# Hybrid block with gated convolution, gated attention heads and embedding gate

A Trainium2 kernel in Tile, and a series of changes to it. Each change is traced through the code, then its result is given.

The kernel normalises 512 rows of `x`, transposes them into `hn_hi` and `hn_lo`, and forms its projections as three matmuls per product (`mm3`) on operands split into a high and a low part. Weights stream through the four-slot `wraw` pool and are split mainly by ScalarE and VectorE into `wsplit` tiles, while TensorE accumulates in the PSUM pools `ps_mm` and `ps_x`. Post-processing is written as Python generators: `step` and `tick` advance each one by a stage between groups of matmuls, so the order of ticks fixes the order in which the compute engines receive their instructions. Four heads and a gated convolution feed a merge, an output projection, an embedding gate and a final norm that is stored row block by row block. The framework derives semaphores from the reads and writes of tiles, and a tile of a tag takes a slot once an earlier tile's accesses are done.

## The inputs

The reference program's inputs, by name, type and shape:

~~~text
x: float32 [1, 512, 1024]
p: float32 [1, 1, 512, 256]
g_mix: float32 [1, 1024]
w_in: float32 [1, 1024, 14344]
conv_w: float32 [1, 3, 1024]
conv_b: float32 [1, 1024]
w_a_out: float32 [1, 1024, 1024]
b_gates: float32 [1, 8]
g_head: float32 [1, 2048]
w_b_out: float32 [1, 2048, 1024]
w_o: float32 [1, 1024, 1024]
g_ple: float32 [1, 1024]
w_ple_gate: float32 [1, 1024, 1024]
w_ple: float32 [1, 256, 1024]
g_final: float32 [1024]
~~~

## The kernel

This version passes the check below. Parts that the changes do not touch are left out, as marked.

~~~python
from collections import deque
from contextlib import ExitStack
import concourse.bass as bass
import concourse.tile as tile
from concourse import mybir
from concourse.masks import make_identity
from concourse._compat import with_exitstack
F32 = mybir.dt.float32
F32R = mybir.dt.float32r
AF = mybir.ActivationFunctionType
ALU = mybir.AluOpType
P = 128
S = 512
NT = S // P
D = 1024
KT = D // P
PLE = 256
NH = 4
DK = 256
DV = 512
EPS = 1e-6
NEG = -1e30
LOW = 2.0 ** -32
XA, BA, CA, ZA = 0, 1024, 2048, 3072
Q, K, V, O, ZB = 4096, 5120, 6144, 8192, 10240
IG, GA, GB = 12288, 12296, 13320
HC = 4
HH = HC // 2
CW = 512
NRAW = 4
@with_exitstack
def hybrid_block(ctx, tc, x, p, g_mix, w_in, conv_w, conv_b, w_a_out, b_gates, g_head,
# ... lines 33 to 35 left out
    ET = mybir.EngineType
    ctx.enter_context(tc.manual_schedule(engines={ET.PE, ET.Activation, ET.DVE, ET.Pool}))
    const = ctx.enter_context(tc.tile_pool(name="const", bufs=1))
    wraw = ctx.enter_context(tc.tile_pool(name="wraw", bufs=NRAW))
    wsplit = ctx.enter_context(tc.tile_pool(name="wsplit", bufs=2))
    ps_mm = ctx.enter_context(tc.tile_pool(name="ps_mm", bufs=4, space=bass.MemoryType.PSUM))
    ps_x = ctx.enter_context(tc.tile_pool(name="ps_x", bufs=4, space=bass.MemoryType.PSUM))
    dram = ctx.enter_context(tc.tile_pool(name="dram", bufs=1, space=bass.MemoryType.DRAM))
    def open_pool(name, bufs=1, **kw):
        c = tc.tile_pool(name=name, bufs=bufs, reuse_waits="tile", **kw)
        return c, c.__enter__()
    def close(*cs):
        for c in cs:
            c.__exit__(None, None, None)
# ... lines 50 to 57 left out
    def chunk(view, k0, pieces):
        got, pos = [], 0
        for c, n in pieces:
            got.append((view[:, k0:k0 + HC, c:c + n], slice(0, HC), slice(pos, pos + n)))
            pos += n
        chunks.append(got)
        return len(chunks) - 1
    def block(view, pieces, halves=(0, HC)):
        for k0 in halves:
            operands.append((chunk(view, k0, pieces), []))
# ... lines 68 to 119 left out
    def load_raw(between=None):
        i = state["raw"]
        state["raw"] += 1
        raws[i] = spare[i] if i in spare else wraw.tile([P, HC, CW], F32, name=f"wraw{i}", tag="wraw")
        for src, ks, cs in chunks[i]:
            nc.sync.dma_start(raws[i][:, ks, cs], src)
            if between:
                between = between()
        if i in begun:
            active.append(begin_sum(i))
    def add_chunk(to, c, ks):
        for src, _, cs in chunks[c]:
            nc.gpsimd.dma_start(raws[to][:, ks, cs], src[:, ks, :], accum_op=ALU.add)
    def begin_sum(i):
        yield
        yield
        for h in range(2):
            add_chunk(i, begun[i], slice(HH * h, HH * h + HH))
    def load_free():
        while state["raw"] < len(chunks):
            i = state["raw"]
            if (spare[i] is None) if i in spare else (sum(c not in spare for c in raws) >= NRAW):
                break
            load_raw()
    def split_tiles(i, h):
        parts = [wsplit.tile([P, HH, CW], F32R, name=f"w{u}{i}{h}", tag=f"w{u}{h}", align_bytes=256)
                 for u in ("hi", "lo")]
        splits.setdefault(i, []).append(parts)
        return raws[operands[i][0]][:, HH * h:HH * h + HH, :], *parts
    def split_half(i, h, e_lo=None):
        t, hi, lo = split_tiles(i, h)
        act.activation(hi, t, AF.Copy)
        (e_lo or dve).tensor_tensor(lo, t, hi.bitcast(F32), ALU.subtract)
        ks = slice(HH * h, HH * h + HH)
        for to, c, eng in operands[i][1]:
            if eng is not None:
                eng.tensor_tensor(raws[to][:, ks, :], raws[to][:, ks, :], raws[c][:, ks, :], ALU.add)
            else:
                add_chunk(to, c, ks)
        if h == 1:
            done(i)
    def done(i):
        for c in [c for c in raws if last_use[c] == i]:
            del raws[c]
        load_free()
    def queue_split():
        i = state["split"]
        if i < len(operands):
            state["split"] = i + 1
            pieces.extend((i, h) for h in range(2))
    def next_operand(follow=True):
        i = state["use"]
        state["use"] += 1
# ... lines 173 to 178 left out
    def tick():
        new = [g for g in fresh if not next(g, True)]
        fresh.clear()
        if pieces:
            split_half(*pieces.popleft())
        active[:] = [g for g in active if not next(g, True)] + new
    def step(*some):
        tick()
        fresh.extend(g for g in some if g is not None)
    def drain():
        while active or fresh:
            tick()
    def mm3(ps, a, b, first, last, **kw):
        pe.matmul(ps, lhsT=a[0], rhs=b[0], start=first, stop=False, **kw)
        pe.matmul(ps, lhsT=a[0], rhs=b[1], start=False, stop=False, **kw)
        pe.matmul(ps, lhsT=a[1], rhs=b[0], start=False, stop=last, **kw)
    def cut(hi, lo, src, scale=None):
        if scale is None:
            act.activation(hi, src, AF.Copy)
            dve.tensor_tensor(lo, src, hi.bitcast(F32), ALU.subtract)
        else:
            act.activation(hi, src, AF.Copy, scale=scale)
            dve.scalar_tensor_tensor(lo, src, scale, hi.bitcast(F32), ALU.mult, ALU.subtract)
    def newton(e, a, r):
        dve.tensor_tensor(e, a, r, ALU.mult)
        dve.tensor_tensor(e, e, r, ALU.mult)
        dve.tensor_scalar(e, e, -0.5, 1.5, ALU.mult, ALU.add)
    ident = const.tile([P, P], F32, name="ident")
    make_identity(nc, ident)
    cmask = const.tile([P, P], F32, name="cmask")
# ... lines 209 to 211 left out
    mhalf = const.tile([P, NT], F32, name="mhalf")
    pool.memset(mhalf, -0.5)
    ones = const.tile([P, 1], F32, name="ones")
    dve.memset(ones, 1.0)
    c158 = const.tile([P, 1], F32, name="c158")
    dve.memset(c158, 1.875)
    ple_d = dram.tile([P, NT, D], F32, name="ple_d")
    mx_d = dram.tile([NH, S], F32, name="mx_d")
    yt_d = [dram.tile([P, 2, HC, H2], F32, name=f"yt_d{h}") for h in range(NH)]
    qk_d = {h: dram.tile([P, 4, S], F32, name=f"qk_d{h}") for h in (1, 3)}
    sg_d = [dram.tile([P, NT, CW], F32, name=f"sg_d{g}") for g in range(4)]
    z_d = {h: dram.tile([P, NT, DV], F32, name=f"z_d{h}") for h in (1, 3)}
    hn_ctx, hnp = open_pool("hn", side="right")
    hn_hi = hnp.tile([P, KT, S], F32R, name="hn_hi", align_bytes=256)
    hn_lo = hnp.tile([P, KT, S], F32R, name="hn_lo", align_bytes=256)
    hn = (hn_hi, hn_lo)
    hs_ctx, hsp = open_pool("hs", side="right")
    hs = {i: [hsp.tile([P, HC, H2], F32R, name=f"hs{i}{u}", align_bytes=256) for u in range(2)] for i in (1, 0, 3, 2)}
    tp_ctx, tp = open_pool("temps")
    def temp(tag, name=None, dt=F32):
        return tp.tile([P, S], dt, name=name or tag, tag=tag, bufs={"c": 3}.get(tag, 2))
    order = ["ma", "mb"]
    def bank(m, tag=None):
        return ps_mm.tile([P, S], F32, name="mm", tag=tag or order[m // 2], bufs=2)
    def block_fm(post=None):
        pss = [None] * 4
        for c in range(2):
            w = next_operand()
            for m in range(4):
# ... lines 241 to 245 left out
                step(post(m, pss[m]) if c == 1 else None)
    def strassen(lhs, sink, fm=False, groups=1, place=None, at_once=False):
        acc, bb, cc, sn, sv = ([None, None] for _ in range(5))
        def product(j, banks, tag, task):
# ... lines 250 to 265 left out
        def snap(to, i, tag, src, scale):
            to[i] = temp(tag)
            act.activation(to[i], src, AF.Copy, scale=scale)
        def out(u, v, op, n, t):
            c = place(n, t) if place else temp("c")
            dve.tensor_tensor(c, u, v, op)
            return c
        def t1(i):
            snap(sn, i, "s", acc[i], 1.0)
            yield
        def t2(i):
            c = out(sn[i], bb[i], ALU.add, 0, i)
            yield
            yield from sink(0, i, c)
        def t3(i):
            snap(sv, i, "v", cc[i], 1.0)
            yield
        def t5(i):
            snap(sn, i, "s", acc[i], -1.0)
            c = out(sn[i], cc[i], ALU.subtract, 1, i)
            yield
            yield from sink(1, i, c)
        def t6(i):
            snap(sn, i, "s", acc[i], -1.0)
            c = out(sn[i], sv[i], ALU.subtract, 1, 2 + i)
            if not at_once:
                yield
            yield from sink(1, 2 + i, c)
# ... lines 294 to 302 left out
    def sink_conv(c, zb, ya, last):
# ... lines 304 to 307 left out
        def turned():
            pts = [ps_x.tile([P, S], F32, name="ptu", tag="x") for _ in range(2)]
            for f in range(2):
                for t in range(NT):
                    pe.transpose(pts[f][:, t * P:(t + 1) * P], um[:, t, f * P:(f + 1) * P], ident)
            return pts
        def taps(f, pt):
            for j in (1, 0):
                to = v[:, f, 2 - j:]
                dve.scalar_tensor_tensor(to, pt[:, :S - 2 + j], w[f][j], to, ALU.mult, ALU.add)
        def gated(f):
            dve.tensor_tensor(v[:, f, :], v[:, f, :], g[:, f, :], ALU.mult)
        def high(f):
            act.activation(ya[0][:, c + f, :], v[:, f, :], AF.Copy)
        def rest(f):
            dve.tensor_tensor(ya[1][:, c + f, :], v[:, f, :], ya[0][:, c + f, :].bitcast(F32), ALU.subtract)
        def move(i, on_dve, of=blocks, to=g):
            k, q = divmod(i, P // B)
            src = of[k * B:(k + 1) * B].rearrange("p t (f q a) -> p t f q a", q=P // B, a=B)[:, :, :, q]
# ... lines 327 to 331 left out
        def first_tap(f, pt):
            act.activation(v[:, f, :], pt, AF.Identity, scale=w[f][2], bias=b[f])
        def after():
            yield
            late = not ya
            if late:
                ya.extend(hp.tile([P, KT, S], F32R, name=f"ya{i}", tag=t, align_bytes=256) for i, t in enumerate(("qk", "vv")))
# ... lines 339 to 361 left out
        def after_last():
# ... lines 363 to 368 left out
            for n_act, n_dve in ((7, 5), (7, 5), (4, 4)):
                for i in range(n_act + n_dve):
                    n, of, to = todo.popleft()
                    move(n, i >= n_act, of, to)
                if not todo:
                    for f in range(2):
                        first_tap(f, ut[:, f, :])
                yield
            for f in range(2):
                taps(f, ut[:, f, :])
            for some in (gated, high, rest):
                for f in range(2):
                    some(f)
                yield
        def product_of(t, x, y):
            dve.tensor_tensor(um[:, t, :], x, y, ALU.mult)
            if t == NT - 1:
                active.append(after_last() if last else after())
            yield
        def sink(n, t, src):
            if n == 0:
                if t < 2:
                    dve.tensor_tensor(um[:, t, :], src[:, :H2], src[:, H2:], ALU.mult)
                    return
                x = temp("c", "cx")[:, :H2]
                act.activation(x, src[:, :H2], AF.Copy)
                active.append(product_of(t, x, src[:, H2:]))
                yield
            elif t % 2:
                bs, zs = (zb[:, t - 1:t + 1, i * H2:(i + 1) * H2] for i in range(2))
                z = temp("e", "cz").rearrange("p (t f) -> p t f", t=2)
                act.activation(z, zs, AF.Sigmoid)
                dve.tensor_tensor(bs, bs, zs, ALU.mult)
# ... lines 402 to 405 left out
        return sink
    start_ctx, sp = open_pool("start")
    pin = sp.tile([P, NT, PLE], F32, name="pin", tag="hsf0", align_bytes=256)
    p_v = p[0, 0].rearrange("(t p) c -> p t c", p=P)
    state["raw"] = 1
    raws[0] = wraw.tile([P, HC, CW], F32, name="wraw0", tag="wraw")
    def load_ple(q, queue=nc.sync):
        src, ks, cs = chunks[0][q]
        queue.dma_start(raws[0][:, ks, cs], src)
    for i, queue in enumerate((nc.sync, nc.scalar)):
        queue.dma_start(pin[:, 2 * i:2 * i + 2, :], p_v[:, 2 * i:2 * i + 2, :])
    for q in range(2):
        load_ple(q)
    warm, *ptp = (ps_x.tile([P, S], F32, name="ptp", tag="x") for _ in range(3))
    zeros = [nc.const_aps.tensor(0.0, [P, n], F32).bitcast(F32R) for n in (P, S)]
    for _ in range(8):
        pe.matmul(warm, lhsT=zeros[0], rhs=zeros[1], start=True, stop=True)
    pT = [sp.tile([P, 2, S], F32R, name=f"pT{i}", tag="pT" if i else "hsf1", align_bytes=256) for i in range(2)]
    wg = sp.tile([P, KT, P], F32R, name="wg", align_bytes=256)
    prow = sp.tile([64, P], F32, name="prow")
    wg_raw = sp.tile([P, KT, 2 * NH], F32, name="wg_raw")
    bg = sp.tile([NH, 2], F32, name="bg")
    ss = sp.tile([P, NT], F32, name="ss")
    tmp = [sp.tile([P, NT], F32, name=f"rtmp{i}") for i in range(3)]
    ples = [temp(u, f"ple{i}") for i, u in enumerate("cccessvv")]
    xin = sp.tile([P, NT, D], F32, name="xin", tag="xin")
    hnf = sp.tile([P, KT, S], F32, name="hnf")
    sq = hnf[:, 0:2, :].rearrange("p k s -> p (k s)")
    x_v = x[0].rearrange("(t p) d -> p t d", p=P)
    for t in range(NT):
        nc.sync.dma_start(xin[:, t, :], x_v[:, t, :])
        if t % 2:
            load_ple(2 + t // 2)
    pool.memset(wg.bitcast(F32), 0.0)
    nc.sync.dma_start(prow[0:8, :], g_mix[0].rearrange("(c p) -> c p", p=P))
    nc.sync.dma_start(prow[8:32, :], conv_w[0].rearrange("j (c p) -> (j c) p", p=P))
    nc.sync.dma_start(prow[32:40, :], conv_b[0].rearrange("(c p) -> c p", p=P))
    nc.sync.dma_start(prow[40:56, :], g_head[0].rearrange("(c p) -> c p", p=P))
    nc.sync.dma_start(prow[56:64, :], g_ple[0].rearrange("(c p) -> c p", p=P))
    load_raw()
    nc.sync.dma_start(wg_raw, w_in_v[:, :, IG:IG + 2 * NH])
    nc.sync.dma_start(bg, b_gates[0].rearrange("(g h) -> h g", g=2))
    prm = const.tile([P, 64], F32, name="prm")
    gm = prm[:, 0:8]
    cw = prm[:, 8:32]
    cb = prm[:, 32:40]
    gh = prm[:, 40:56]
    gp = prm[:, 56:64]
    def turn_p(k):
        for t in range(NT):
            pe.transpose(ptp[k][:, t * P:(t + 1) * P], pin[:, t, k * P:(k + 1) * P], ident)
    def square_x(t):
        act.activation(sq, xin[:, t, :], AF.Square, accum_out=ss[:, t:t + 1])
    def power_x(t):
        dve.tensor_scalar(tmp[0][:, t:t + 1], ss[:, t:t + 1], 1.0 / D, EPS, ALU.mult, ALU.add)
        pool.tensor_tensor(tmp[1][:, t:t + 1], tmp[0][:, t:t + 1], mhalf[:, :1], ALU.pow)
    def newton_x(t):
        a, r, e = (u[:, t:t + 1] for u in tmp)
        dve.scalar_tensor_tensor(e, r, a, r, ALU.mult, ALU.mult)
        dve.tensor_scalar(e, e, -0.5, 1.5, ALU.mult, ALU.add)
    def scale_x(t, cs):
        dve.tensor_scalar(xin[:, t, cs], xin[:, t, cs], *(u[:, t:t + 1] for u in tmp[1:]), ALU.mult, ALU.mult)
    def turn_x(k, ts=range(NT), pt=None):
        if pt is None:
            pt = ps_x.tile([P, S], F32, name="pt", tag="x")
        for t in ts:
            pe.transpose(pt[:, t * P:(t + 1) * P], xin[:, t, k * P:(k + 1) * P], ident)
        return pt
    def cut_x(k, pt):
        cut(hn_hi[:, k, :], hn_lo[:, k, :], pt, gm[:, k:k + 1])
    def join_x(k):
        dve.tensor_tensor(hnf[:, k:k + 2, :], hn_hi[:, k:k + 2, :].bitcast(F32), hn_lo[:, k:k + 2, :].bitcast(F32), ALU.add)
    def keep_ple(t, n, on_dve=False):
        u, ps = ples[4 * n + t], pss[n, t]
        if on_dve:
            dve.tensor_copy(u, ps)
        else:
            act.activation(u, ps, AF.Copy)
    for h in range(2):
        split_tiles(0, h)
    def quarter(q):
        hi, lo = (u[:, q % HH, :] for u in splits[0][q // HH])
        return hi, lo, raws[0][:, q, :]
    def high(q):
        hi, _, raw = quarters[q]
        act.activation(hi, raw, AF.Copy)
    def low(hi, lo, src):
        dve.tensor_tensor(lo, src, hi.bitcast(F32), ALU.subtract)
    quarters = [quarter(q) for q in range(4)]
    whi, wlo = ([u[i] for u in quarters] for i in range(2))
    splits.pop(0)
    state["split"] = 2
    state["use"] = 1
    del raws[0]
    pss = {(0, t): bank(t) for t in range(NT)}
    PART = [(0, 0), (1, 0), (0, 1)]
    def ple_pass(n, k, i, ts=range(NT)):
        u, v = PART[i]
        for t in ts:
            pe.matmul(pss[n, t], lhsT=pT[u][:, k, t * P:(t + 1) * P], rhs=(whi, wlo)[v][2 * n + k],
                      start=(k, i) == (0, 0), stop=(k, i) == (1, 2))
    first, second = (0, 1), (2, 3)
    turn_p(0)
    dve.tensor_copy(pT[0][:, 0, :], ptp[0])
    high(0)
    low(pT[0][:, 0, :], pT[1][:, 0, :], ptp[0])
    low(*quarters[0])
    turn_p(1)
    high(1)
    low(*quarters[1])
    cut(pT[0][:, 1, :], pT[1][:, 1, :], ptp[1])
    for t in first:
        square_x(t)
    for i in range(3):
        ple_pass(0, 0, i)
    for t in range(NT):
        for i in range(3):
            ple_pass(0, 1, i, (t,))
    whole, front, back = slice(0, D), slice(0, CW), slice(CW, D)
    power_x(0)
    keep_ple(0, 0, True)
    high(2)
    newton_x(0)
    power_x(1)
    scale_x(0, whole)
    keep_ple(1, 0)
    keep_ple(2, 0)
    low(*quarters[2])
    newton_x(1)
    for cs in (front, back):
        scale_x(1, cs)
    for t in second:
        square_x(t)
    power_x(2)
    dve.tensor_copy(whi[3], quarters[3][2])
    power_x(3)
    keep_ple(3, 0)
    for t in second:
        newton_x(t)
        scale_x(t, front)
    pss.update({(1, t): ps_x.tile([P, S], F32, name="mmp", tag="x") for t in range(NT)})
    for i in range(3):
        ple_pass(1, 0, i)
    pts = [turn_x(k, first, bank(k)) for k in range(HC - 1)]
    pe.transpose(pts[2][:, H2:H2 + 64], prow, ident[:64, :64])
    for i in range(2):
        ple_pass(1, 1, i)
    pts.append(turn_x(HC - 1, first, bank(HC - 1)))
    dve.tensor_copy(prm, pts[2][:, H2:H2 + 64])
    low(*quarters[3])
    split_half(1, 0)
    for k in range(HC):
        turn_x(k, second, pts[k])
    ple_pass(1, 1, 2)
    for k in range(HC):
        if k == HC - 1:
            keep_ple(0, 1)
        cut_x(k, pts[k])
        if k == 1:
            for t in second:
                scale_x(t, back)
    for t in range(1, NT):
        keep_ple(t, 1)
    split_half(1, 1, pool)
    for g in range(2):
        src = wg_raw[:, :, g * NH:(g + 1) * NH]
        dve.tensor_copy(wg[:, :, 32 * g:32 * g + NH], src)
        dve.tensor_tensor(wg[:, :, 64 + 32 * g:64 + 32 * g + NH], src,
                          wg[:, :, 32 * g:32 * g + NH].bitcast(F32), ALU.subtract)
    for n in range(2):
        for t in range(NT):
            nc.sync.dma_start(ple_d[:, t, n * CW:(n + 1) * CW], ples[4 * n + t])
    load_free()
    pss = [bank(m) for m in range(4)]
    state["use"] = 2
    state["split"] = 3
    w = splits.pop(1)
    for h in range(2):
        for m in range(4):
            for kt in range(HH):
                mm3(pss[m], [u[:, kt, m * P:(m + 1) * P] for u in w[h]], [u[:, h * HH + kt, :] for u in hn],
                    h == 0 and kt == 0, False)
            if HC * h + m in range(1, HC + 1):
                k = HC * h + m + HC - 1
                cut_x(k, turn_x(k))
            if h and m % 2:
                split_half(2, m // 2)
            if m % 2:
                join_x(HC * h + m - 1)
    def left():
        a11, a12 = (hnf[:, c * HC:(c + 1) * HC, :H2] for c in range(2))
        a21, a22 = (hnf[:, c * HC:(c + 1) * HC, H2:] for c in range(2))
        hsf = [sp.tile([P, HC, H2], F32, name=f"hsf{i}", tag=f"hsf{i}", align_bytes=256) for i in range(2)]
        yield
        dve.tensor_tensor(hsf[0], a22, a21, ALU.subtract)
        dve.tensor_tensor(hsf[1], hsf[0], a11, ALU.add)
        yield
        dve.tensor_tensor(a12, hsf[1], a12, ALU.subtract)
        dve.tensor_tensor(a21, a11, a21, ALU.subtract)
        yield
        low = None
        for i, src, scale in ((0, hsf[0], 1.0), (3, a12, 1.0), (1, hsf[1], -1.0), (2, a21, 1.0)):
            act.activation(hs[i][0], src, AF.Copy, scale=scale)
            if low:
                dve.scalar_tensor_tensor(*low)
            low = (hs[i][1], src, scale, hs[i][0].bitcast(F32), ALU.mult, ALU.subtract)
            yield
        dve.scalar_tensor_tensor(*low)
    hq = [[u[:, c * HC:(c + 1) * HC, v * H2:(v + 1) * H2] for u in hn] for c, v in ((0, 0), (1, 0), (1, 1))]
    hn_lhs = [hq[0], hq[1], hs[0], hs[3], hs[1], hs[2], hq[2]]
    def keep_qk(m, ps, wait=None):
        u = temp("eevv"[m], "qk_s")
        act.activation(u, ps, AF.Copy)
        if wait is None:
            nc.gpsimd.dma_start(qk_d[1][:, m, :], u)
        else:
            wait.append(u)
        yield
    B = nc.vector.STREAM_SQUARE_SIZE
    rows32 = sp.tile([B, 8, S], F32, name="rows", tag="xin")
    rows = rows32[:NH]
    turned = sp.tile([B, 14, P], F32, name="turned")
    li, lf, la, u1, off, bcf, ul0f, mxf = (rows[:, i, :] for i in range(8))
    bc, ul0, mx, lfv = (u.rearrange("h (t l) -> h t l", l=P) for u in (bcf, ul0f, mxf, lf))
    PAIR = {(j, t): t * (t + 1) // 2 + j for t in range(NT) for j in range(t + 1)}
    ul = rows[:, 2:5, :].rearrange("h a b -> h (a b)").rearrange("h (n s) -> h n s", s=P)
    mrow = lf
    carry = const.tile([NH, NT], F32, name="carry")
    def gate_rows():
        pool.memset(rows32[:, 1:5, :], 0.0)
        for g, dst in enumerate((li, lf)):
            act.activation(dst, psg[64 + 32 * g:64 + 32 * g + NH, :], AF.Identity, bias=bg[:, g:g + 1])
        yield
        for g, dst in enumerate((li, lf)):
# ... lines 640 to 677 left out
    colsb = const.tile([P, 56], F32, name="colsb")
    enm = const.tile([P, NT, NH], F32, name="enm")
    cols = const.tile([P, 8, NT], F32, name="cols")
    w = next_operand()
    psg = ps_x.tile([P, S], F32, name="psg", tag="x")
# ... lines 683 to 692 left out
    def sink_gate(g):
        def sink(n, t, src):
            sg = temp("e", "sg") if n == 0 and t > 1 else src
            act.activation(sg, src, AF.Sigmoid)
            nc.gpsimd.dma_start(sg_d[g + n][:, t, :], sg)
            yield
        return sink
    qk_0 = []
    block_fm(lambda m, ps: keep_qk(m, ps, qk_0))
    drain()
    close(start_ctx)
    POFF = [0, 512, 896, 1152]
    T0 = [0, 128, 256, 384]
    def ptile(u, j, t):
        a = POFF[j] + (t - j) * P
        return u[:, a:a + P]
    def turning(h, half, place=None):
        both = hp.tile([P, 2, NT, DV], F32, name="yc", tag="vv", align_bytes=256)
        spare, blocks, spread = both[:, 0], both[:, 0], both[:, 1].rearrange("p t v -> p (t v)")
        n = NT
        if half:
            n = NT // 2
            blocks, spread = both[:, 1, :n], both[:, 1, n:].rearrange("p t v -> p (t v)")
        if place is not None:
            spread = place.rearrange("p t v -> p (t v)")
        spread = spread.rearrange("p (v s) -> p v s", v=HC)
        def turn(y, t):
            dve.transpose(blocks[:, t % n, :], y[:, t, :])
        def move(i, on_dve):
            b, q = divmod(i, P // B)
            src = blocks[b * B:(b + 1) * B].rearrange("p t (v q a) -> p t v q a", q=P // B, a=B)[:, :, :, q]
            dst = spread[q * B:(q + 1) * B].rearrange("p v (t b a) -> p t v b a", t=n, a=B)[:, :, :, b]
            if on_dve:
                dve.tensor_copy(dst, src)
            else:
                act.activation(dst, src, AF.Copy)
        def put(i, queue=nc.gpsimd):
            queue.dma_start(yt_d[h][:, i], spread if half else spread[:, :, i * H2:(i + 1) * H2])
        return turn, move, put, spare
    def moves(move, plan):
        todo = deque(range((P // B) ** 2))
        for n_act, n_dve in plan:
            for i in range(max(n_act, n_dve)):
                if i < n_act:
                    move(todo.popleft(), False)
                if i < n_dve:
                    move(todo.popleft(), True)
            yield
        assert not todo
    def finish(h, y, tools):
        turn, move, put, _ = tools or turning(h, False, m[:, :2, :] if h == NH - 1 else None)
        if h % 2 == 0:
            yield from moves(move, [(2, 0), (2, 0), (1, 0), (1, 0), (2, 0), (2, 0), (3, 0), (3, 0)])
            put(0)
            for t in (2, 3):
                turn(y, t)
                yield
            yield from moves(move, [(1, 2), (1, 2), (0, 2), (0, 2), (1, 2), (1, 2)])
            put(1, nc.scalar)
            return
        for _ in range(4):
            yield
        for ts in ((0,), (1,), (2,), (3,)) if h == 1 else ((0, 1), (), (2,), (3,)):
            for t in ts:
                turn(y, t)
            yield
        yield from moves(move, [(1, 1)] * 8 if h == 1 else [(2, 0), (2, 1), (1, 1), (1, 1), (1, 1), (2, 1), (1, 1)])
        for i in range(2):
            put(i, nc.scalar if h == 1 else nc.gpsimd)
    def qk_tile():
        both = hp.tile([P, 2, 4, S], F32R, name="qk", tag="qk", align_bytes=256)
        return [both[:, i] for i in range(2)]
    def recut(h, raw, qk):
        for _ in range(7):
            yield
        for m in range(4):
            nc.sync.dma_start(raw[:, m, :], qk_d[h][:, m, :])
        for _ in range(5):
            yield
# ... lines 772 to 778 left out
    def load_maxima(h):
        mxbs.append(hq2.tile([P, S], F32, name="mxb"))
        nc.scalar.dma_start(mxbs[0], mx_d[h].partition_broadcast(P))
    def scores(h, qk, pr, pp, done):
# ... lines 783 to 792 left out
        mxd = hq2.tile([P, NT, P], F32, name="mxd")
# ... lines 794 to 798 left out
        for k in range(NT + 3):
            if k < NT:
                t0 = min(T0[k], 256)
                sc[k] = ps_x.tile([P, S], F32, name="sc", tag="x")
# ... lines 803 to 838 left out
    def head(h, qk):
        vv = []
        def sink_qk(n, t, src):
# ... lines 842 to 848 left out
            if not qk:
                qk.extend(qk_tile())
            cut(*[u[:, fs, ps] for u in qk], src)
            yield
        if h == 2:
            strassen(hn_lhs, sink_qk, True)
        pr = [hq2.tile([P, 1280], F32R, name=f"pr{i}", align_bytes=256) for i in range(2)]
        pp = hq2.tile([P, 1280], F32, name="pp")
        gt = []
        def sink_vo(n, t, src):
            if n == 0:
                for _ in range(2 if t < 2 and h else 0):
                    yield
                if not vv:
                    both = hp.tile([P, 2, NT, DV], F32R, name="vv", tag="vv", align_bytes=256)
                    vv.extend(both[:, i] for i in range(2))
                act.activation(vv[0][:, t, :], src, AF.Copy)
                if t < 2:
                    yield
                dve.tensor_tensor(vv[1][:, t, :], src, vv[0][:, t, :].bitcast(F32), ALU.subtract)
            elif h % 2:
                so = temp("e", "so")
                act.activation(so, src, AF.Sigmoid)
                dve.tensor_tensor(gt[0][:, t, :], gt[0][:, t, :], so, ALU.mult)
# ... lines 873 to 875 left out
        def scored():
            both = hp.tile([P, 2, NT, DV], F32, name="gty", tag="qk", align_bytes=256)
            gt.extend(both[:, i] for i in range(2))
            if h % 2:
                nc.gpsimd.dma_start(gt[0], z_d[h])
        active.append(scores(h, qk, pr, pp, scored))
        strassen(hn_lhs, sink_vo)
        gt, y = gt
        def weighted_sum(t, ps):
            dve.tensor_scalar(y[:, t, :], ps, inv[:, t:t + 1], None, ALU.mult)
            junk = temp("e", "junk")
            act.activation(junk, y[:, t, :], AF.Square, accum_out=hss[:, t:t + 1])
            if (h, t) == (NH - 1, NT - 1):
                yield from rsqrt()
            yield
        for t in range(NT):
            ps = ps_x.tile([P, S], F32, name="pv", tag="x")
            for j in range(t + 1):
                mm3(ps, [ptile(u, j, t) for u in pr], [u[:, j, :] for u in vv], j == 0, j == t)
            step(weighted_sum(t, ps))
        def norm(t):
            dve.scalar_tensor_tensor(y[:, t, :], y[:, t, :], hr[:, t:t + 1], gt[:, t, :], ALU.mult, ALU.mult)
        def rsqrt():
            a, r, e = htmp
            dve.tensor_scalar(a, hss, 1.0 / DV, EPS, ALU.mult, ALU.add)
            pool.tensor_tensor(r, a, mhalf, ALU.pow)
            yield
            newton(e, a, r)
            dve.tensor_tensor(hr, r, e, ALU.mult)
            for t in range(NT) if h % 2 else ():
                norm(t)
                if t == 1:
                    yield
        def sink_z(n, t, src):
            sz = temp("e", "sz")
            act.activation(sz, src, AF.Sigmoid)
            if n == 1:
# ... lines 913 to 923 left out
            if t < 2:
                yield
                if not tools:
                    tools.extend(turning(h, True))
                tools[0](y, t)
                yield
        tools = []
        if h < NH - 1:
            active.append(rsqrt())
        if h % 2 == 0:
            strassen(hn_lhs, sink_z)
# ... lines 935 to 938 left out
    qks = [qk_tile()] + [[] for _ in range(3)]
    for h in range(NH):
        y, tools = head(h, qks[h])
        active.append(finish(h, y, tools))
        if h % 2 == 0:
            active.append(recut(h + 1, tools[3], qks[h + 1]))
            strassen(hn_lhs, sink_gate(h))
    close(hq_ctx)
    ya = []
    mp_ctx, mp = open_pool("merge")
    m = mp.tile([P, NT, D], F32, name="m", tag="m")
    cv_ctx, cvp = open_pool("conv")
    zb = cvp.tile([P, NT, S], F32, name="zb")
# ... lines 952 to 956 left out
    yf = {h: (wbp if h == 3 else yfp).tile([P, 2, HC, H2], F32, name=f"yf{h}", tag=f"yf{h}", align_bytes=256) for h in (0, 2, 1, 3)}
    for h in (0, 2, 1, 3):
        nc.gpsimd.dma_start(yf[h], yt_d[h])
    hsf = wbp.tile([P, 2, HC, H2], F32, name="yhs", tag="yhs", align_bytes=256)
    hsf = [hsf[:, g] for g in range(2)]
    units = {}
    def left_high(k):
# ... lines 964 to 966 left out
        both = wbp.tile([P, 2, HC, H2], F32R, name=f"l{k}", tag=f"ring{k % 3}", align_bytes=256)
# ... lines 968 to 971 left out
    def scale_head(h):
        for v in range(HC):
            act.activation(yf[h][:, :, v, :], yf[h][:, :, v, :], AF.Copy, scale=gh[:, HC * h + v:HC * h + v + 1])
# ... lines 975 to 998 left out
    def first_quarter(i):
        if i == 12:
            first.append(sgp.tile([P, 2, CW], F32, name="mblocks", align_bytes=256))
# ... lines 1002 to 1008 left out
    def left_heads():
        yield
        for k in range(3, 14):
# ... lines 1012 to 1018 left out
            if k == 5:
                spare[place_b12] = wbp.tile([P, HC, CW], F32, name="wraws", tag="yhs", align_bytes=256)
# ... lines 1021 to 1026 left out
    def load_gate(to):
        if todo:
            n, t = todo.popleft()
            nc.gpsimd.dma_start(to, sg_d[n][:, t, :])
            sgb.append(to)
    def gate_conv(n):
        sga = [temp(u, "sga") for u in ("ssvv", "sscc")[n]]
        for t in range(NT):
            nc.sync.dma_start(sga[t], sg_d[2 + n][:, t, :])
        def post(t, ps):
            dve.tensor_tensor(m[:, t, n * CW:(n + 1) * CW], sga[t], ps, ALU.mult)
            yield
        return post
    active.append(left_first())
    pss = {(n, t): ps_x.tile([P, S], F32, name="mma", tag="x") if n else bank(t) for n in range(2) for t in range(NT)}
    post = [gate_conv(0)]
    for c in range(2):
# ... lines 1044 to 1059 left out
        if c == 0:
            close(cv_ctx)
            sg_ctx, sgp = open_pool("gates")
            for i in range(4):
                load_gate(temp("e", "sgb") if i > 1 else sgp.tile([P, S], F32, name=f"sgx{i}"))
    la = hp.tile([P, 2, 2, HC, H2], F32R, name="la", tag="qk", align_bytes=256)
    xr = hp.tile([P, NT, D], F32, name="xr", tag="vv", align_bytes=256)
# ... lines 1067 to 1072 left out
    def quarter_turned(h, n):
        pts = [ps_x.tile([P, S], F32, name="pth", tag="x") for _ in range(2)]
        for i in range(HC):
            for t in range(2):
                k = n * HC + i
                pe.transpose(pts[i // 2][:, (i % 2) * H2 + t * P:(i % 2) * H2 + (t + 1) * P],
                             m[:, 2 * h + t, k * P:(k + 1) * P], ident)
        return [(slice(2 * i, 2 * i + 2), pts[i].rearrange("p (f s) -> p f s", f=2)) for i in range(2)]
    def cut_quarter(to, q):
        for ks, pt in q:
            cut(*[u[:, ks, :] for u in to], pt)
    made = []
    def keep_quarter(to, q):
        for ks, pt in q:
            act.activation(to[:, ks, :], pt, AF.Copy)
# ... lines 1088 to 1106 left out
    def lefts_3():
# ... lines 1108 to 1124 left out
        u = yfp.tile([P, 2, HC, H2], F32R, name="lc", tag="yf2", align_bytes=256)
# ... lines 1126 to 1141 left out
    def load_x():
        for i, t in enumerate((2, 3, 0, 1)):
            if i % 2 == 0:
                yield
            for n in range(2):
                nc.scalar.dma_start(xs[t][:, n * CW:(n + 1) * CW], x[0, t * P:(t + 1) * P, n * CW:(n + 1) * CW])
# ... lines 1148 to 1153 left out
    ls = wop.tile([P, 2, 2, HC, H2], F32R, name="ls", tag="ls", align_bytes=256)
    o_s4, o_s3 = ([ls[:, i, v] for v in range(2)] for i in range(2))
    lb = ep.tile([P, 2, 2, HC, H2], F32R, name="lb", tag="lb", align_bytes=256)
    o_s2, o_a12 = ([lb[:, i, v] for v in range(2)] for i in range(2))
    gfin = ep.tile([P, D], F32, name="gfin")
    ess = ep.tile([P, NT, 2], F32, name="ess")
    etot = ep.tile([P, NT], F32, name="etot")
    er = ep.tile([P, NT], F32, name="er")
    etmp = [ep.tile([P, NT], F32, name=f"etmp{i}") for i in range(3)]
    half = [slice(0, CW), slice(CW, D)]
    ple = {}
    def load_ends():
        u = wop.tile([P, NT, D], F32, name="ple", tag="ls", align_bytes=256)
        for t in (2, 3, 0, 1):
            nc.sync.dma_start(u[:, t, :], ple_d[:, t, :])
            ple[t] = u[:, t, :]
        nc.sync.dma_start(gfin, g_final.partition_broadcast(P))
    h2 = {}
    def turn_to(h, n):
        if h not in h2:
            u = (hp if h else ep).tile([P, 2, KT, H2], F32R, name="h2", tag=("lb", "qk")[h], align_bytes=256)
            h2[h] = [u[:, v] for v in range(2)]
        pts = [ps_x.tile([P, S], F32, name="ptk", tag="x") for _ in range(2)]
# ... lines 1177 to 1212 left out
    def square(t, n):
        act.activation(temp("c", "esq"), xs[t][:, half[n]], AF.Square, accum_out=ess[:, t, n:n + 1])
    for left, banks, tag, row, n, op, last in (
# ... lines 1216 to 1224 left out
        for i in range(2):
            if tag:
                banks[i] = ps_x.tile([P, S], F32, name="mmb", tag="x") if tag == "x" else bank(i, tag)
# ... lines 1228 to 1242 left out
    fss = ep.tile([P, NT, 4], F32, name="fss")
    xg = mp.tile([P, NT, D], F32, name="xg", tag="m")[:, :, half[0]]
    def gated(ps, t, c):
        sl = xs[t][:, c]
        g = temp("e")[:, :c.stop - c.start]
        act.activation(g, ps, AF.Sigmoid, scale=er[:, t:t + 1])
        dve.tensor_tensor(g, g, ple[t][:, c], ALU.mult)
        dve.tensor_tensor(sl, sl, g, ALU.add)
    def squares(t, c, i, on_dve=False):
        if on_dve:
            junk = temp("c")[:, :c.stop - c.start]
            dve.scalar_tensor_tensor(junk, xs[t][:, c], 1.0, xs[t][:, c], ALU.mult, ALU.mult, accum_out=fss[:, t, i:i + 1])
            return
        act.activation(temp("c")[:, :c.stop - c.start], xs[t][:, c], AF.Square, accum_out=fss[:, t, i:i + 1])
    def gate_embedding(t, ps):
        gated(ps, t, half[0])
        yield
        squares(t, half[0], 0)
        pool.tensor_tensor(xg[:, t, :], xs[t][:, half[0]], gfin[:, half[0]], ALU.mult)
    def lhs_x(t, k):
        return [u[:, k, t % 2 * P:(t % 2 + 1) * P] for u in h2[t // 2]]
# ... lines 1264 to 1277 left out
    base = ep.tile([P, NT], F32, name="base")
    wl = []
    def last_part(t, cs, a, b, ps):
        for c in cs:
            if c == len(wl):
                wl.append(next_operand())
            for kt in range(HC):
                mm3(ps[:, :b - a], lhs_x(t, c * HC + kt), [u[kt][:, a:b] for u in wl[c]], c == 0 and kt == 0, c == 1 and kt == HC - 1)
            tick()
    fs = ep.tile([P, NT], F32, name="fs")
    def power(t, i):
        a, r, _ = (u[:, t:t + 1] for u in etmp)
        dve.tensor_scalar(a, fss[:, t, i:i + 1], 1.0 / D, base[:, t:t + 1], ALU.mult, ALU.add)
        pool.tensor_tensor(r, a, mhalf[:, :1], ALU.pow)
    def final_scale(t):
        a, r, e = (u[:, t:t + 1] for u in etmp)
        dve.scalar_tensor_tensor(e, r, a, r, ALU.mult, ALU.mult)
        dve.tensor_scalar(e, e, -0.5, 1.5, ALU.mult, ALU.add)
        dve.tensor_tensor(fs[:, t:t + 1], r, e, ALU.mult)
    def final(t, n, on_act=False):
        y = temp("sv"[n], "y")
        f = fs[:, t:t + 1]
        if n:
            dve.scalar_tensor_tensor(y, xs[t][:, half[n]], f, gfin[:, half[n]], ALU.mult, ALU.mult)
        elif on_act:
            act.activation(y, xg[:, t, :], AF.Copy, scale=f)
        else:
            dve.tensor_scalar(y, xg[:, t, :], f, None, ALU.mult)
        (nc.scalar if on_act and t == NT - 1 else nc.sync).dma_start(out[0, t * P:(t + 1) * P, half[n]], y)
    pss = [bank(t) for t in range(NT)]
    for t in range(2):
        last_part(t, [0], 0, CW, pss[t])
    drain()
    for t in range(3):
        last_part(t, [1] if t < 2 else [0, 1], 0, CW, pss[t])
    psl = ps_x.tile([P, S], F32, name="mml", tag="x")
    last_part(3, [0, 1], 0, CW // 2, pss[3])
    last_part(3, [0, 1], CW // 2, CW, psl)
    dve.tensor_scalar(base, fss[:, :, 0], 1.0 / D, EPS, ALU.mult, ALU.add)
    dve.tensor_scalar(base[:, 3:4], base[:, 3:4], LOW, None, ALU.mult)
    q = [slice(CW, CW + CW // 2), slice(CW + CW // 2, D)]
    gated(pss[0], 0, half[1])
    squares(0, half[1], 1)
    power(0, 1)
    gated(pss[1], 1, half[1])
    squares(1, half[1], 1)
    power(1, 1)
    final_scale(0)
    for n in range(2):
        final(0, n)
    final_scale(1)
    for n in range(2):
        final(1, n)
    gated(pss[2], 2, half[1])
    squares(2, half[1], 1)
    power(2, 1)
    gated(pss[3][:, :CW // 2], 3, q[0])
    squares(3, q[0], 1)
    final_scale(2)
    final(2, 1)
    dve.tensor_scalar(base[:, 3:4], fss[:, 3, 1:2], LOW / D, base[:, 3:4], ALU.mult, ALU.add)
    gated(psl[:, :CW // 2], 3, q[1])
    a, r, e = (u[:, 3:4] for u in etmp)
    act.activation(e, ones, AF.Abs_reciprocal_sqrt)
    squares(3, q[1], 2, True)
    act.activation(r, fss[:, 3, 2:3], AF.Abs_reciprocal_sqrt, scale=LOW / D, bias=base[:, 3:4])
    dve.tensor_scalar(a, fss[:, 3, 2:3], LOW / D, base[:, 3:4], ALU.mult, ALU.add)
    final(2, 0, True)
    dve.scalar_tensor_tensor(e, r, a, r, ALU.mult, ALU.mult)
    dve.tensor_scalar(a, e, 0.375, -1.25, ALU.mult, ALU.add)
    dve.scalar_tensor_tensor(e, e, a, c158, ALU.mult, ALU.add)
    dve.scalar_tensor_tensor(fs[:, 3:4], r, LOW ** 0.5, e, ALU.mult, ALU.mult)
    final(3, 0, True)
    final(3, 1)
    close(ep_ctx, mp_ctx, hp_ctx, tp_ctx, wo_ctx, yf_ctx)
_INS = ["x", "p", "g_mix", "w_in", "conv_w", "conv_b", "w_a_out", "b_gates", "g_head",
        "w_b_out", "w_o", "g_ple", "w_ple_gate", "w_ple", "g_final"]
def kernel(**inputs):
    import numpy as np
    import concourse.bacc as bacc
    from concourse.bass_utils import run_bass_kernel_spmd as run
    nc = bacc.Bacc("TRN2", target_bir_lowering=False, num_devices=1)
    arrays, args = {}, []
    for name in _INS:
        a = np.ascontiguousarray(inputs[name])
        arrays[f"in_{name}"] = a
        args.append(nc.dram_tensor(f"in_{name}", a.shape, mybir.dt.from_np(a.dtype), kind="ExternalInput").ap())
    args.append(nc.dram_tensor("out_0", (1, S, D), F32, kind="ExternalOutput").ap())
# ... lines 1366 to 1370 left out
~~~

## The check

Each version is built for the chip and then run in the instruction-level simulator with its race detector on. The run must end, and the outputs must be finite and agree with the reference within bounds. A version can fail by a data race (a PSUM bank conflict among them), a semaphore race, a deadlock, NaN or inf, wrong values, a read of memory that it has not written, or a refusal by the build. The simulator fills memory that was never written with NaN and refuses most reads of bytes that still belong to an earlier tile. Tile gives a tile its slot at its first write; tiles of one tag take their slots in the order in which the code first writes them, while other ready work may be reordered; a deadlock over slots is found when the kernel is built.

## Change 1, to the kernel above

~~~diff
--- before.py
+++ after.py
@@ -423,6 +423,11 @@
     pT = [sp.tile([P, 2, S], F32R, name=f"pT{i}", tag="pT" if i else "hsf1", align_bytes=256) for i in range(2)]
     wg = sp.tile([P, KT, P], F32R, name="wg", align_bytes=256)
     prow = sp.tile([64, P], F32, name="prow")
+    nc.scalar.dma_start(prow[0:8, :], g_mix[0].rearrange("(c p) -> c p", p=P))
+    nc.scalar.dma_start(prow[8:32, :], conv_w[0].rearrange("j (c p) -> (j c) p", p=P))
+    nc.scalar.dma_start(prow[32:40, :], conv_b[0].rearrange("(c p) -> c p", p=P))
+    nc.scalar.dma_start(prow[40:56, :], g_head[0].rearrange("(c p) -> c p", p=P))
+    nc.scalar.dma_start(prow[56:64, :], g_ple[0].rearrange("(c p) -> c p", p=P))
     wg_raw = sp.tile([P, KT, 2 * NH], F32, name="wg_raw")
     bg = sp.tile([NH, 2], F32, name="bg")
     ss = sp.tile([P, NT], F32, name="ss")
@@ -437,11 +442,6 @@
         if t % 2:
             load_ple(2 + t // 2)
     pool.memset(wg.bitcast(F32), 0.0)
-    nc.sync.dma_start(prow[0:8, :], g_mix[0].rearrange("(c p) -> c p", p=P))
-    nc.sync.dma_start(prow[8:32, :], conv_w[0].rearrange("j (c p) -> (j c) p", p=P))
-    nc.sync.dma_start(prow[32:40, :], conv_b[0].rearrange("(c p) -> c p", p=P))
-    nc.sync.dma_start(prow[40:56, :], g_head[0].rearrange("(c p) -> c p", p=P))
-    nc.sync.dma_start(prow[56:64, :], g_ple[0].rearrange("(c p) -> c p", p=P))
     load_raw()
     nc.sync.dma_start(wg_raw, w_in_v[:, :, IG:IG + 2 * NH])
     nc.sync.dma_start(bg, b_gates[0].rearrange("(g h) -> h g", g=2))
@@ -518,10 +518,13 @@
         square_x(t)
     for i in range(3):
         ple_pass(0, 0, i)
+    pe.transpose(warm[:, :64], prow, ident[:64, :64])
+    dve.tensor_copy(prm, warm[:, :64])
     for t in range(NT):
         for i in range(3):
             ple_pass(0, 1, i, (t,))
     whole, front, back = slice(0, D), slice(0, CW), slice(CW, D)
+    part = sp.tile([P, 1], F32, name="part")
     power_x(0)
     keep_ple(0, 0, True)
     high(2)
@@ -547,22 +550,20 @@
     for i in range(3):
         ple_pass(1, 0, i)
     pts = [turn_x(k, first, bank(k)) for k in range(HC - 1)]
-    pe.transpose(pts[2][:, H2:H2 + 64], prow, ident[:64, :64])
-    for i in range(2):
-        ple_pass(1, 1, i)
+    ple_pass(1, 1, 0)
     pts.append(turn_x(HC - 1, first, bank(HC - 1)))
-    dve.tensor_copy(prm, pts[2][:, H2:H2 + 64])
-    low(*quarters[3])
-    split_half(1, 0)
     for k in range(HC):
         turn_x(k, second, pts[k])
-    ple_pass(1, 1, 2)
+    low(*quarters[3])
+    for i in (1, 2):
+        ple_pass(1, 1, i)
+    split_half(1, 0)
     for k in range(HC):
         if k == HC - 1:
             keep_ple(0, 1)
         cut_x(k, pts[k])
         if k == 1:
-            for t in second:
+            for t in range(1, NT):
                 scale_x(t, back)
     for t in range(1, NT):
         keep_ple(t, 1)
@@ -585,9 +586,9 @@
             for kt in range(HH):
                 mm3(pss[m], [u[:, kt, m * P:(m + 1) * P] for u in w[h]], [u[:, h * HH + kt, :] for u in hn],
                     h == 0 and kt == 0, False)
-            if HC * h + m in range(1, HC + 1):
-                k = HC * h + m + HC - 1
-                cut_x(k, turn_x(k))
+            if HC * h + m in (2, 4):
+                for k in range(HC * h + m + 2, HC * h + m + 4):
+                    cut_x(k, turn_x(k))
             if h and m % 2:
                 split_half(2, m // 2)
             if m % 2:
@@ -1348,7 +1349,10 @@
     dve.scalar_tensor_tensor(e, e, a, c158, ALU.mult, ALU.add)
     dve.scalar_tensor_tensor(fs[:, 3:4], r, LOW ** 0.5, e, ALU.mult, ALU.mult)
     final(3, 0, True)
-    final(3, 1)
+    y = temp("v", "y")
+    for c in q:
+        dve.scalar_tensor_tensor(y[:, c.start - CW:c.stop - CW], xs[3][:, c], fs[:, 3:4], gfin[:, c], ALU.mult, ALU.mult)
+        nc.sync.dma_start(out[0, 3 * P:, c], y[:, c.start - CW:c.stop - CW])
     close(ep_ctx, mp_ctx, hp_ctx, tp_ctx, wo_ctx, yf_ctx)
 _INS = ["x", "p", "g_mix", "w_in", "conv_w", "conv_b", "w_a_out", "b_gates", "g_head",
         "w_b_out", "w_o", "g_ple", "w_ple_gate", "w_ple", "g_final"]
~~~

The change loads prow early through nc.scalar, transposes it into warm to fill prm, reorders the ple_pass, scaling and turn_x work, and stores the last output tile in two halves. Two things are to be checked: whether scale_x multiplies each part of xin exactly once before turn_x reads it, and whether warm still owns its ps_x slot when prm is copied from it.

`scale_x` works in place: it multiplies `xin[:, t, cs]` by the two column-`t` factors in `tmp[1:]` and writes the product back. Row block 0 gets `scale_x(0, whole)` once. Row blocks 2 and 3 get `front` in `for t in second:` and `back` under `if k == 1:`, once each.

Row block 1 differs. `for cs in (front, back): scale_x(1, cs)` still stands after `newton_x(1)`, so columns 512 to 1023 are scaled there. The loop under `if k == 1:` now runs over `range(1, NT)` and calls `scale_x(1, back)` again. Both calls precede `turn_x(4)` to `turn_x(7)`, which read those columns inside the projection loop. Columns 128 to 255 of `hn` for k 4 to 7, which are rows 128 to 255 of `x`, therefore carry the inverse root mean square twice.

`warm` keeps its slot: it and the two `ptp` tiles hold three of four `ps_x` slots, and the `mmp` tiles are first written after `dve.tensor_copy(prm, warm[:, :64])`. The doubled factor enters `hn` and every projection of those rows, a systematic error far beyond rounding.

Verdict: it gives wrong values.

Result: the version gave wrong values.

~~~text
output 0 (1, 512, 1024): relative error 3.241e-02 (under 2e-2 is asked for); farthest at (0, 229, 223): 7.070401668548584 for 19.34264373779297
~~~

## Change 2, to the kernel above

~~~diff
--- before.py
+++ after.py
@@ -1348,7 +1348,10 @@
     dve.scalar_tensor_tensor(e, e, a, c158, ALU.mult, ALU.add)
     dve.scalar_tensor_tensor(fs[:, 3:4], r, LOW ** 0.5, e, ALU.mult, ALU.mult)
     final(3, 0, True)
-    final(3, 1)
+    y = temp("v", "y")
+    for c in q:
+        dve.scalar_tensor_tensor(y[:, c.start - CW:c.stop - CW], xs[3][:, c], fs[:, 3:4], gfin[:, c], ALU.mult, ALU.mult)
+        nc.sync.dma_start(out[0, 3 * P:, c], y[:, c.start - CW:c.stop - CW])
     close(ep_ctx, mp_ctx, hp_ctx, tp_ctx, wo_ctx, yf_ctx)
 _INS = ["x", "p", "g_mix", "w_in", "conv_w", "conv_b", "w_a_out", "b_gates", "g_head",
         "w_b_out", "w_o", "g_ple", "w_ple_gate", "w_ple", "g_final"]
~~~

The change replaces final(3, 1) by two half-width multiplies into one tile y, each followed by its own store to out. Two things are to be checked: whether the slices in q, shifted by CW, cover y and the columns of out from CW to D exactly once, and whether the tag "v" slot that y takes is free of earlier stores when y is first written.

`q` is `[slice(CW, CW + CW // 2), slice(CW + CW // 2, D)]`, that is columns 512:768 and 768:1024. Shifted by `CW` they are 0:256 and 256:512 of `y`, which is 512 wide. `out[0, 3 * P:, c]` names rows 384 to 511, 128 rows for 128 partitions. Each column of `y` is written once and each column of `out` from 512 to 1023 is stored once; `final(3, 0, True)` stores the other half. The inputs are ready in program order: `gated` has written `xs[3]` for both `q[0]` and `q[1]`, and `fs[:, 3:4]` is written before `final(3, 0, True)`.

`temp` gives tag "v" two slots. `final(0, 1)`, `final(1, 1)` and `final(2, 1)` each take one, while the calls with `n` equal to 0 use tag "s". The new `y` comes next, so its first multiply waits until one of the two earlier tiles is released, which needs that tile's store to have completed. Those stores depend only on multiplies already ahead in VectorE's order, so the wait ends.

Verdict: it passes the check.

Result: the version passed the check.

## Change 3, on top of change 2

~~~diff
--- before.py
+++ after.py
@@ -886,7 +886,9 @@
             junk = temp("e", "junk")
             act.activation(junk, y[:, t, :], AF.Square, accum_out=hss[:, t:t + 1])
             if (h, t) == (NH - 1, NT - 1):
-                yield from rsqrt()
+                rest = rsqrt()
+                next(rest)
+                active.append(rest)
             yield
         for t in range(NT):
             ps = ps_x.tile([P, S], F32, name="pv", tag="x")
@@ -902,6 +904,8 @@
             yield
             newton(e, a, r)
             dve.tensor_tensor(hr, r, e, ALU.mult)
+            if h == NH - 1:
+                yield
             for t in range(NT) if h % 2 else ():
                 norm(t)
                 if t == 1:
~~~

For the last head, the change starts rsqrt inside weighted_sum, appends the remainder to active as its own generator, and adds a yield between the write of hr and the norm calls. Two things are to be checked: whether rest, appended to active during tick, is kept and advanced to its end, and whether every norm(t) on y is issued before finish issues turn(y, t).

`step` calls `tick()` before it extends `fresh`, so `weighted_sum(3)` of the last head first runs in the next tick, call it T, in the line that builds `new`. There `next(rest)` issues `a` and the Pool power and stops at the first `yield`; `active.append(rest)` follows. The comprehension over `active` comes later in the same tick, so it advances `rest` through `newton`, the write of `hr` and the added `yield`. A bare `yield` gives None, and `not next(g, True)` keeps the generator. T+1 issues `norm(0)` and `norm(1)`, T+2 issues `norm(2)` and `norm(3)`, and then `rest` ends and is dropped.

`finish(h, y, tools)` is appended only after `head` returns, when `weighted_sum(3)` has already been handed to `step`. Its first advance is therefore no earlier than T. Its `for _ in range(4): yield` uses four advances, so `turn(y, 0)` and `turn(y, 1)` are issued no earlier than T+4. All four `norm` calls precede them on VectorE, and the framework orders the reads of `y` after those writes.

Verdict: it passes the check.

Result: the version passed the check.

## Change 4, on top of change 3

~~~diff
--- before.py
+++ after.py
@@ -742,7 +742,8 @@
     def finish(h, y, tools):
         turn, move, put, _ = tools or turning(h, False, m[:, :2, :] if h == NH - 1 else None)
         if h % 2 == 0:
-            yield from moves(move, [(2, 0), (2, 0), (1, 0), (1, 0), (2, 0), (2, 0), (3, 0), (3, 0)])
+            yield from moves(move, [(2, 0), (2, 0), (1, 0), (1, 0), (2, 0), (2, 0), (3, 0), (3, 0)] if h else
+                             [(2, 0), (2, 0), (2, 0), (0, 0), (2, 0), (2, 0), (3, 0), (3, 0)])
             put(0)
             for t in (2, 3):
                 turn(y, t)
~~~

For head 0 only, the change moves one ScalarE block copy in the first plan of finish from the fourth tick to the third, leaving the fourth empty. Two things are to be checked: whether blocks holds the results of turn(y, 0) and turn(y, 1) before any move reads it, and whether the new plan issues all sixteen moves into spread before put(0).

For an even head `blocks` is `both[:, 1, :n]` with `n` equal to 2, and `turn(y, t)` fills `blocks[:, t % n, :]` on all 128 partitions with one `dve.transpose`. Every `move` reads both `t` slices of a 32-partition band. Both plans begin with `(2, 0)`, so `move(0)` and `move(1)` in the first tick already need both transposes issued, exactly as in the version it starts from. The copy that shifts is `move(5)`, from the fourth tick to the third. That is still two ticks after the first reads, so it asks for nothing earlier, and its read of `blocks` is ordered after the transposes.

`moves` starts with `(P // B) ** 2` entries, 4 times 4, or sixteen. The head 0 plan sums to 2+2+2+0+2+2+3+3, which is sixteen; `(0, 0)` gives an empty loop and only a `yield`. `assert not todo` holds, and both plans have eight ticks. `put(0)` follows the whole `yield from`, so all sixteen writes of `spread` precede the store in the code and the store waits for them.

Verdict: it passes the check.

Result: the version passed the check.

## Change 5, on top of change 2

~~~diff
--- before.py
+++ after.py
@@ -413,9 +413,10 @@
         src, ks, cs = chunks[0][q]
         queue.dma_start(raws[0][:, ks, cs], src)
     for i, queue in enumerate((nc.sync, nc.scalar)):
-        queue.dma_start(pin[:, 2 * i:2 * i + 2, :], p_v[:, 2 * i:2 * i + 2, :])
-    for q in range(2):
-        load_ple(q)
+        queue.dma_start(pin[:, 2 * i:2 * i + 2, :P], p_v[:, 2 * i:2 * i + 2, :P])
+    load_ple(0)
+    nc.sync.dma_start(pin[:, :, P:], p_v[:, :, P:])
+    load_ple(1)
     warm, *ptp = (ps_x.tile([P, S], F32, name="ptp", tag="x") for _ in range(3))
     zeros = [nc.const_aps.tensor(0.0, [P, n], F32).bitcast(F32R) for n in (P, S)]
     for _ in range(8):
@@ -434,15 +435,16 @@
     x_v = x[0].rearrange("(t p) d -> p t d", p=P)
     for t in range(NT):
         nc.sync.dma_start(xin[:, t, :], x_v[:, t, :])
-        if t % 2:
-            load_ple(2 + t // 2)
+        if t in (0, 3):
+            load_ple(2 + t // 3)
     pool.memset(wg.bitcast(F32), 0.0)
-    nc.sync.dma_start(prow[0:8, :], g_mix[0].rearrange("(c p) -> c p", p=P))
-    nc.sync.dma_start(prow[8:32, :], conv_w[0].rearrange("j (c p) -> (j c) p", p=P))
-    nc.sync.dma_start(prow[32:40, :], conv_b[0].rearrange("(c p) -> c p", p=P))
-    nc.sync.dma_start(prow[40:56, :], g_head[0].rearrange("(c p) -> c p", p=P))
-    nc.sync.dma_start(prow[56:64, :], g_ple[0].rearrange("(c p) -> c p", p=P))
-    load_raw()
+    def load_rows():
+        nc.sync.dma_start(prow[0:8, :], g_mix[0].rearrange("(c p) -> c p", p=P))
+        nc.sync.dma_start(prow[8:32, :], conv_w[0].rearrange("j (c p) -> (j c) p", p=P))
+        nc.sync.dma_start(prow[32:40, :], conv_b[0].rearrange("(c p) -> c p", p=P))
+        nc.sync.dma_start(prow[40:56, :], g_head[0].rearrange("(c p) -> c p", p=P))
+        nc.sync.dma_start(prow[56:64, :], g_ple[0].rearrange("(c p) -> c p", p=P))
+    load_raw(lambda: load_rows)
     nc.sync.dma_start(wg_raw, w_in_v[:, :, IG:IG + 2 * NH])
     nc.sync.dma_start(bg, b_gates[0].rearrange("(g h) -> h g", g=2))
     prm = const.tile([P, 64], F32, name="prm")
@@ -505,55 +507,66 @@
             pe.matmul(pss[n, t], lhsT=pT[u][:, k, t * P:(t + 1) * P], rhs=(whi, wlo)[v][2 * n + k],
                       start=(k, i) == (0, 0), stop=(k, i) == (1, 2))
     first, second = (0, 1), (2, 3)
+    whole, front, back = slice(0, D), slice(0, CW), slice(CW, D)
+    w_first = split_tiles(1, 0)
+    def high_first(k):
+        act.activation(w_first[1][:, k, :], w_first[0][:, k, :], AF.Copy)
+    def low_first(k):
+        t, hi, lo = (u[:, k, :] for u in w_first)
+        low(hi, lo, t)
     turn_p(0)
-    dve.tensor_copy(pT[0][:, 0, :], ptp[0])
     high(0)
+    for i in range(2):
+        cs = slice(i * H2, (i + 1) * H2)
+        dve.tensor_copy(pT[0][:, 0, cs], ptp[0][:, cs])
     low(pT[0][:, 0, :], pT[1][:, 0, :], ptp[0])
     low(*quarters[0])
+    ple_pass(0, 0, 0)
     turn_p(1)
     high(1)
     low(*quarters[1])
     cut(pT[0][:, 1, :], pT[1][:, 1, :], ptp[1])
-    for t in first:
-        square_x(t)
-    for i in range(3):
+    square_x(0)
+    high(2)
+    square_x(1)
+    for i in (1, 2):
         ple_pass(0, 0, i)
     for t in range(NT):
         for i in range(3):
             ple_pass(0, 1, i, (t,))
-    whole, front, back = slice(0, D), slice(0, CW), slice(CW, D)
     power_x(0)
     keep_ple(0, 0, True)
-    high(2)
     newton_x(0)
+    scale_x(0, whole)
     power_x(1)
-    scale_x(0, whole)
+    low(*quarters[2])
     keep_ple(1, 0)
-    keep_ple(2, 0)
-    low(*quarters[2])
+    square_x(2)
     newton_x(1)
-    for cs in (front, back):
-        scale_x(1, cs)
-    for t in second:
-        square_x(t)
+    scale_x(1, front)
     power_x(2)
+    keep_ple(2, 0, True)
+    square_x(3)
     dve.tensor_copy(whi[3], quarters[3][2])
     power_x(3)
     keep_ple(3, 0)
-    for t in second:
-        newton_x(t)
-        scale_x(t, front)
+    newton_x(2)
+    scale_x(2, front)
     pss.update({(1, t): ps_x.tile([P, S], F32, name="mmp", tag="x") for t in range(NT)})
     for i in range(3):
         ple_pass(1, 0, i)
     pts = [turn_x(k, first, bank(k)) for k in range(HC - 1)]
-    pe.transpose(pts[2][:, H2:H2 + 64], prow, ident[:64, :64])
     for i in range(2):
         ple_pass(1, 1, i)
     pts.append(turn_x(HC - 1, first, bank(HC - 1)))
-    dve.tensor_copy(prm, pts[2][:, H2:H2 + 64])
+    pe.transpose(pts[3][:, H2:H2 + 64], prow, ident[:64, :64])
+    newton_x(3)
+    scale_x(3, front)
     low(*quarters[3])
-    split_half(1, 0)
+    dve.tensor_copy(prm, pts[3][:, H2:H2 + 64])
+    for k in range(HH):
+        high_first(k)
+    low_first(0)
     for k in range(HC):
         turn_x(k, second, pts[k])
     ple_pass(1, 1, 2)
@@ -580,18 +593,17 @@
     state["use"] = 2
     state["split"] = 3
     w = splits.pop(1)
-    for h in range(2):
+    for kt in range(HC):
+        h, k = divmod(kt, HH)
         for m in range(4):
-            for kt in range(HH):
-                mm3(pss[m], [u[:, kt, m * P:(m + 1) * P] for u in w[h]], [u[:, h * HH + kt, :] for u in hn],
-                    h == 0 and kt == 0, False)
-            if HC * h + m in range(1, HC + 1):
-                k = HC * h + m + HC - 1
-                cut_x(k, turn_x(k))
-            if h and m % 2:
+            mm3(pss[m], [u[:, k, m * P:(m + 1) * P] for u in w[h]], [u[:, kt, :] for u in hn], kt == 0, False)
+            if kt == 1 and m % 2:
+                for i in (HC + m - 1, HC + m):
+                    cut_x(i, turn_x(i))
+            elif kt == 2 and m % 2:
                 split_half(2, m // 2)
-            if m % 2:
-                join_x(HC * h + m - 1)
+            elif kt == 3:
+                join_x(2 * m)
     def left():
         a11, a12 = (hnf[:, c * HC:(c + 1) * HC, :H2] for c in range(2))
         a21, a22 = (hnf[:, c * HC:(c + 1) * HC, H2:] for c in range(2))
~~~

The change splits and reorders the start-up loads, issues the prow loads through load_raw's between, splits operand 1's first half by k, and runs the first projection kt by kt. Two things are to be checked: whether both k slices of the lo tile in w_first are written before mm3 reads them, and whether scale_x covers back of xin for every t before turn_x reads it.

`w_first = split_tiles(1, 0)` creates the high and low tiles for operand 1, half 0, and puts them in `splits[1]`. `split_half(1, 0)`, which wrote both k slices, is gone. In its place `for k in range(HH): high_first(k)` writes both slices of the high tile, but only `low_first(0)` is called for the low one. `split_half(1, 1, pool)` writes the tiles of the other half. No line writes slice 1 of the half 0 low tile.

The projection loop reaches `kt` equal to 1, where `divmod(kt, HH)` gives `h` 0 and `k` 1. At `m` equal to 0, `mm3` takes `u[:, 1, 0:P]` from both tiles of `w[0]`, and its third matmul reads `a[1]`, the unwritten slice.

`scale_x` has a second fault: row block 1 gets only `front`, and `for t in second:` scales `back` for blocks 2 and 3, so `turn_x(4)` to `turn_x(7)` read raw `xin[:, 1, back]`. That yields only wrong numbers at the final comparison, while the unwritten weight slice stops the simulator at the matmul.

Verdict: it reads memory that it has not written, or goes out of bounds.

Result: the version read memory that it had not written, or went out of bounds.

~~~text
RuntimeError: Attempt to read data for sbuf tensor wlo10_193 (id: 50) accessed memory that's uninitialized
~~~

## Change 6, on top of change 2

~~~diff
--- before.py
+++ after.py
@@ -742,7 +742,8 @@
     def finish(h, y, tools):
         turn, move, put, _ = tools or turning(h, False, m[:, :2, :] if h == NH - 1 else None)
         if h % 2 == 0:
-            yield from moves(move, [(2, 0), (2, 0), (1, 0), (1, 0), (2, 0), (2, 0), (3, 0), (3, 0)])
+            yield from moves(move, [(2, 0), (2, 0), (1, 0), (1, 0), (2, 0), (2, 0), (3, 0), (3, 0)] if h else
+                             [(2, 0), (2, 0), (2, 0), (0, 0), (2, 0), (2, 0), (3, 0), (3, 0)])
             put(0)
             for t in (2, 3):
                 turn(y, t)
@@ -902,6 +903,8 @@
             yield
             newton(e, a, r)
             dve.tensor_tensor(hr, r, e, ALU.mult)
+            if h == NH - 1:
+                yield
             for t in range(NT) if h % 2 else ():
                 norm(t)
                 if t == 1:
~~~

The change moves one ScalarE copy in head 0's finish plan a tick earlier and adds a yield between the write of hr and the norm calls of the last head. Two things are to be checked: whether rsqrt issues every norm(t) on y before the last head's finish issues turn(y, t), and whether head 0's plan issues all sixteen moves into spread before put(0).

In the last head `weighted_sum(3)` enters `fresh` after a tick, so its first advance is in the next tick, T, where `yield from rsqrt()` issues `a` and the Pool power. T+1 issues `newton` and `hr` and stops at the added `yield`. T+2 issues `norm(0)` and `norm(1)`; T+3 issues `norm(2)` and `norm(3)`. `finish` is appended after `head` returns, so its first advance is no earlier than T. Its four bare yields take it through T+3, and the group `(0, 1)` of `turn` calls is issued no earlier than T+4. Every `norm` thus stands ahead of every `turn` on VectorE, the last `norm` at least one tick before the first `turn`, and the framework orders the transposes' reads of `y` after those writes.

For head 0, `if h else` selects the second list: 2+2+2+0+2+2+3+3 is sixteen, equal to `(P // B) ** 2`. The pair `(0, 0)` runs no iteration and yields, so `todo` is empty at the `assert`. `put(0)` comes after the whole `yield from moves(...)`, and its store waits for all sixteen writes of `spread`.

Verdict: it passes the check.

Result: the version passed the check.
